# A change to a kernel

A Trainium2 kernel in raw Bass. Each change is traced through the code before it is run; then its result is given, and at the end why.

## The inputs

From the reference program:

~~~python
D_MODEL = 1024
BATCH = 1
SEQ = 256
DEPTH = 2
GRID_W = 64
CTX_LEN = 256
MLA_HEADS = 8
MLA_NOPE = 64
MLA_ROPE = 32
MLA_V = 64
MLA_Q_LORA = 256
MLA_KV_LORA = 128
MLA_SCALE = (MLA_NOPE + MLA_ROPE) ** -0.5
NA_HEADS = 4
NA_HEAD_DIM = 64
NA_WIN_R = 8
NA_WIN_C = 16
NA_COL_BLOCK = 16
NA_KEY_COLS = 32
NA_SCALE = NA_HEAD_DIM ** -0.5
FT_GROUPS = 4
FT_GROUP_DIM = 64
N_EXPERTS = 16
N_GROUPS = 4
EXPERTS_PER_GROUP = N_EXPERTS // N_GROUPS
TOP_K = 2
EXPERT_FF = 256
ROPE_THETA = 10000.0
NORM_EPS = 1e-6
Q_BLOCK = 128
NEG_INF = -1e30
N_BRANCH = 3
MLA_WIDTH = MLA_HEADS * MLA_V
NA_WIDTH = NA_HEADS * NA_HEAD_DIM
FT_WIDTH = FT_GROUPS * FT_GROUP_DIM
IN_SPLITS = (MLA_Q_LORA, MLA_KV_LORA, MLA_ROPE, NA_WIDTH, NA_WIDTH, NA_WIDTH, FT_WIDTH)
IN_WIDTH = sum(IN_SPLITS)
kernel_name = 'hybrid_mla_natten_fnet_groupmoe_block'
_drawn_inputs = setup_inputs
def setup_inputs(seed: int = 0) -> dict:
    key = jax.random.key(seed)
    ks = jax.random.split(key, 32)
    cnt = [0]
    def nrm(shape, scale):
        k = ks[cnt[0]]
        cnt[0] += 1
        return jax.random.normal(k, shape, jnp.float32) * scale
    D = D_MODEL
    L = DEPTH
    return {
        'x': nrm((BATCH, SEQ, D), 1.0),
        'c': nrm((BATCH, D), 1.0),
        'ctx': nrm((BATCH, CTX_LEN, D), 1.0),
        'c_ctx': nrm((D,), 1.0),
        'w_ada': nrm((L, D, 6 * D), 0.5 * D ** -0.5),
        'b_ada': nrm((L, 6 * D), 0.02),
        'norm1_g': 1.0 + nrm((L, D), 0.05),
        'norm2_g': 1.0 + nrm((L, D), 0.05),
        'w_in': nrm((L, D, IN_WIDTH), D ** -0.5),
        'q_norm_g': 1.0 + nrm((L, MLA_Q_LORA), 0.05),
        'w_q_up': nrm((L, MLA_Q_LORA, MLA_HEADS * (MLA_NOPE + MLA_ROPE)), MLA_Q_LORA ** -0.5),
        'kv_norm_g': 1.0 + nrm((L, MLA_KV_LORA), 0.05),
        'w_kv_up': nrm((L, MLA_KV_LORA, MLA_HEADS * (MLA_NOPE + MLA_V)), MLA_KV_LORA ** -0.5),
        'na_rpb': nrm((L, NA_HEADS, 2 * NA_WIN_R - 1, 2 * NA_WIN_C - 1), 0.1),
        'w_gate': nrm((L, D, N_BRANCH * D), D ** -0.5),
        'b_gate': nrm((L, N_BRANCH * D), 0.02),
        'w_br_mla': nrm((L, MLA_WIDTH, D), MLA_WIDTH ** -0.5),
        'w_br_na': nrm((L, NA_WIDTH, D), NA_WIDTH ** -0.5),
        'w_br_ft': nrm((L, FT_WIDTH, D), FT_WIDTH ** -0.5),
        'w_out': nrm((L, D, D), D ** -0.5),
        'router_w': nrm((D, N_EXPERTS), D ** -0.5),
        'router_bias': nrm((N_EXPERTS,), 0.01),
        'w_e_gate': nrm((L, N_EXPERTS, D, EXPERT_FF), D ** -0.5),
        'w_e_up': nrm((L, N_EXPERTS, D, EXPERT_FF), D ** -0.5),
        'w_e_down': nrm((L, N_EXPERTS, EXPERT_FF, D), EXPERT_FF ** -0.5),
        'final_norm_g': 1.0 + nrm((D,), 0.05),
    }
def setup_inputs(seed=0):
    import zlib
    import numpy as np
    out = dict(_drawn_inputs(seed))
    spreads = {}
    factors = {'q_norm_g': 6.754, 'kv_norm_g': 8.0, 'na_rpb': 8.0, 'b_gate': 5.925}
    for name, (base, spread) in spreads.items():
        noise = np.random.default_rng([zlib.crc32(name.encode()), seed]).standard_normal(out[name].shape)
        drawn = base * np.exp(spread * noise) if base else spread * noise
        out[name] = jnp.asarray(drawn.astype(out[name].dtype))
    for name, factor in factors.items():
        out[name] = (out[name] * factor).astype(out[name].dtype)
    return out
~~~

## The kernel

This version passes the check below. Parts that the changes do not touch are left out, as marked.

~~~python
from contextlib import ExitStack
import concourse.bass as bass
from concourse import mybir
import numpy as np
F32 = mybir.dt.float32
F32R = mybir.dt.float32r
ALU = mybir.AluOpType
ACT = mybir.ActivationFunctionType
AX = mybir.AxisListType.X
P = 128
D = 1024
KB = D // P
S_LAT = 256
S_CTX = 256
T = S_LAT + S_CTX
DEPTH = 2
# ... lines 17 to 21 left out
FT_G, FT_D = 4, 64
# ... lines 23 to 25 left out
EPS = 1e-6
# ... lines 27 to 30 left out
CH = 2048
CW = 256
N_ADA = MOD * P // CW
N_IN = 6
N_UP = 2
N_MERGE = D // CW
# ... lines 37 to 41 left out
N_MIX = N_IN + N_UP + 4 * N_MERGE + N_OUT
# ... lines 43 to 49 left out
def build(nc, wts, xin, vecs, rope, dft, biases, out):
    ctx = ExitStack()
    with ctx:
# ... lines 53 to 75 left out
        rinv = place("rinv", [P, T], F32)
        vec = place("vec", [P, V_ALL], F32)
        ident = place("ident", [P, P], F32)
        ones = place("ones", [P, P], F32)
        eps = place("eps", [P, 8], F32)
# ... lines 81 to 84 left out
        rs = place("rs", [P, T // P], F32)
# ... lines 86 to 89 left out
        before = place("before", [P, P], F32)
# ... lines 91 to 115 left out
        fpq = [place("fpq", [P, 512], F32, A0 + 89 * K1), rinv]
# ... lines 117 to 125 left out
        xtok = place("xtok", [P, 4, D], F32, A0)
        htok_hi = place("htok_hi", [P, 4, D], F32R, A0 + 16 * K1)
        htok_lo = place("htok_lo", [P, 4, D], F32R, A0 + 32 * K1)
        hu = place("hu", [P, 5, D], F32, A0 + 4 * K1)
        yring = place("yring", [P, 2, D], F32, A0 + 24 * K1)
        yt = place("yt", [P, 4, D], F32, A0 + 4 * K1)
        tq = place("tq", [P, 2, T], F32, A0 + 24 * K1)
        rows_back = place("rows_back", [P, 2 * CW], F32, A0 + 28 * K1)
        yl_hi = place("yl_hi", [P, D], F32R, A0 + 20 * K1)
        yl_lo = place("yl_lo", [P, D], F32R, A0)
# ... lines 136 to 139 left out
        shrow = [place(f"shrow{st}", [P, D], F32, A0 + (64, 84)[st] * K1) for st in range(2)]
        perm = place("perm", [P, 4, 2 * P], F32R, A0 + 56 * K1)
        permT = place("permT", [P, T], F32R, A0 + 60 * K1)
        zeros = place("zeros", [P, D], F32, A0 + 64 * K1)
# ... lines 144 to 149 left out
        sh4 = place("sh4", [P, D], F32R, A0 + 74 * K1)
# ... lines 151 to 174 left out
        o_of = [nc.alloc_sbuf_tensor_at(f"o_sp{l}", [P, KB, 2, T], F32R, offset=A0 - 64 * l) for l in range(DEPTH)]
        by_slot = nc.dram_tensor("by_slot", [7 * P, D], F32).ap()
        gates_by_slot = nc.dram_tensor("gates_by_slot", [7 * P, 4], F32).ap()
        y_by_slot = [nc.dram_tensor(f"y_by_slot{l}", [(6 - 2 * l) * P + 1, D], F32).ap() for l in range(DEPTH)]
        shift_by_stream = nc.dram_tensor("shift_by_stream", [2, D], F32).ap()
        bank = [ctx.enter_context(nc.psum_tensor(f"bank{i}", [P, 512], F32)) for i in range(8)]
        def sem(name):
            return ctx.enter_context(nc.semaphore(name))
        full = [sem(f"bank_full{i}") for i in range(8)]
        free = [sem(f"bank_free{i}") for i in range(8)]
        raw_full = [[sem(f"raw_full{i}_{a}") for a in range(2)] for i in range(RAW + 2)]
# ... lines 186 to 193 left out
        cst_in = [sem(f"cst_in{l}") for l in range(DEPTH)]
        nab_in = [sem(f"nab_in{l}") for l in range(DEPTH)]
        consts = sem("consts")
        cs_done = sem("cs_done")
        xc_done = sem("xc_done")
        z_done = sem("z_done")
        stream_done = sem("stream_done")
        rs_done = sem("rs_done")
        shw_done = sem("shw_done")
        sh2_done = sem("sh2_done")
        sh4_clear = sem("sh4_clear")
        lrow_done = sem("lrow_done")
        slot_i_done = sem("slot_i_done")
        zeros_done = sem("zeros_done")
# ... lines 208 to 230 left out
        sum_done = sem("sum_done")
# ... lines 232 to 270 left out
        of_chunk = [[] for _ in range(8)]
        def results(n, banks=None, chunk=False):
            got = []
            for i in range(n):
# ... lines 275 to 277 left out
                got.append((b, held[b]))
                if chunk:
                    of_chunk[b].append(held[b])
# ... lines 281 to 284 left out
        def items(l):
            got = []
            for h in range(HEADS):
                got.append(("mla", h, 0, 0, T // P))
                if l == 0:
                    got.append(("mla", h, S_LAT, S_LAT, S_CTX // P))
            got.sort(key=lambda it: (it[1] // 2, it[2], it[1]))
            na = []
            for h in range(NA_HEADS):
                na.append(("na", h, 0, 0, T // P))
                if l == 0:
                    na.append(("na", h, S_LAT, S_LAT, S_CTX // P))
            na.sort(key=lambda it: (it[1] // 2, it[2], it[1]))
            return got + na
        norm0 = results(2, chunk=True)
        plan = []
        for l in range(DEPTH):
            s = {"norm1": norm0 if l == 0 else results(2, [4, 5], chunk=True)}
# ... lines 303 to 307 left out
            s["qup"], s["kup"], s["vup"], s["ftp"], s["fto"] = [], [], [], [], []
# ... lines 309 to 318 left out
            s["vup"] += results(3) + results(1, chunk=True)
            its = items(l)
            s["S"] = [results(2, [2 * (i % 2), 2 * (i % 2) + 1]) for i in range(len(its))]
            s["PT"] = [results(nk // 2, [4, 5] if nk > 2 else [4 + i % 2]) for i, (_, _, _, _, nk) in enumerate(its)]
# ... lines 323 to 329 left out
            s["merge"] = []
            for j in range(N_MERGE):
                gate, lead = results(6, chunk=True), results(2, chunk=True)
                c0, c1 = results(1, chunk=True) + results(1), results(2, chunk=True)
                s["merge"].append({"gate": gate, "br": [[lead[0]] + c0, [lead[1]] + c1]})
            s["shift"] = results(1, [6])[0]
            s["sh4"] = results(2, [6, 6]) if l == 0 else []
            s["norm2"] = results(1, [6], chunk=True)
# ... lines 338 to 358 left out
            for p, units in enumerate(shares):
                for a, u_ in enumerate(units):
                    s["Y"][u_] = results(2, [4 + 2 * a, 5 + 2 * a] if len(units) == 2 else
                                         [4 + 2 * ((len(shares) - 1 - p) % 2), 5 + 2 * ((len(shares) - 1 - p) % 2)], chunk=True)
            s["gx"] = [results(1, [3])[0] for i in range(2 * KB)]
            s["back"] = [results(1, [(0, 3, 6, 7, 2, 1)[m % 6]])[0] for m in range(KB)]
            s["ada_back"] = results(1, [7], chunk=True) if l == 0 else []
            plan.append(s)
        last_norm = results(2, [4, 5], chunk=True)
        n_early = 4
        pairs = [((0, p), (0, 4 + p)) for p in range(n_early)]
        rest = [(0, c) for c in range(8, N_ADA)] + [(1, c) for c in range(N_ADA)]
        pairs += [(rest[i], rest[i + 1]) for i in range(0, len(rest), 2)]
        ada = [at_ for pair in pairs for at_ in pair]
        groups = [[m] for m in range(n_early)]
        for n in (4, 4, 4, 2, 4, 2):
            groups.append([groups[-1][-1] + 1 + r for r in range(n)])
# ... lines 376 to 382 left out
        halves_at = {(l, i): [at_ for at_, j in zip(attended[l], plan[l]["ada_at"]) if j == i]
                     for l in range(DEPTH) for i in plan[l]["ada_at"]}
        group_at = {at_: group_of[m][0] for at_, got in halves_at.items() for m, half in got
                    if half == 1 and m == groups[group_of[m][0]][-1]}
        first = {}
# ... lines 388 to 393 left out
        n_dram = DEPTH * N_ADA
        for l in range(DEPTH):
            n_step = plan[l]["n_step"]
            first["in", l] = n_split
            first["moe", l] = n_split + N_MIX
            home += [n_dram + i for i in range(N_MIX)]
            e0 = n_dram + N_MIX
            for i in range(n_step):
                at_ = [(l, i // 4, e0 + 3 * (i % 4) + a) for a in range(3)]
                home += at_[:2]
                if i > 0:
                    home.append(down_at)
                down_at = at_[2]
            home.append(down_at)
# ... lines 408 to 411 left out
            merge = [("mix", s) for s in range(n_split + N_IN + N_UP, n_split + N_MIX)]
            experts = [("mix", s) for s in range(n_split + N_MIX, n_end)]
            if l == 0:
                uses += mix_in
                stream += mix_in + in_attention + merge
            else:
                in_back = [("ada", 2 * m + a) for m in groups[g_back] for a in range(2)]
                uses += in_back + mix_in
                stream += mix_in[0:2] + in_back + mix_in[2:] + merge[0:1] + in_attention + merge[1:]
            uses += in_attention + merge + in_routing + experts
# ... lines 422 to 431 left out
        wide_ring = [(first["moe", l] + (40, 5)[l], first["moe", l] + 3 * plan[l]["n_step"]) for l in range(DEPTH)]
        while len(ring_slot) < len(stream):
# ... lines 434 to 436 left out
            if r and r[0] % 7 < 2:
                ring_slot.append(RAW + r[0] % 7)
            else:
                ring_slot.append(min(range(RAW), key=lambda slot_: turn_of_use[held_by[slot_]]))
                held_by[ring_slot[-1]] = stream[p]
        ring_turn, ring_prev, last_in = [], [], {}
        for p, slot_ in enumerate(ring_slot):
            ring_prev.append(last_in.get(slot_))
            ring_turn.append(ring_slot[:p].count(slot_))
            last_in[slot_] = p
        def in_halves(p):
            kind, n = stream[p]
            return kind == "mix" and any(first["moe", l] <= n < first["moe", l] + 3 * plan[l]["n_step"] for l in range(DEPTH))
# ... lines 450 to 458 left out
        def group_bank(g):
            return 6 + g % 2 if g < n_early else plan[0]["warm"][0][0] if g in g_route else 7
        def group_rows(g):
            return rows0[:, g % 2, :] if g < n_early else rows_back[:] if g == g_back else rows[:, g % 2, :]
        def up_chunk(l, i):
            return first["moe", l] + (3 * i - 1 if i else 0)
        def down_chunk(l, i):
            return first["moe", l] + min(3 * i + 4, 3 * plan[l]["n_step"] - 1)
        def step_halves(l, i):
            got = []
            if i < plan[l]["n_step"]:
# ... lines 470 to 473 left out
        def units_of(l, i):
            return plan[l]["shares"][i // 4]
# ... lines 476 to 489 left out
        def _(sp):
# ... lines 491 to 531 left out
        def _(pool):
            nc.gpsimd.memset(ident[:], 0.0).then_inc(consts, 1)
            nc.gpsimd.memset(ones[:], 1.0).then_inc(consts, 1)
            nc.gpsimd.memset(eps[:, 0:1], EPS).then_inc(consts, 1)
# ... lines 536 to 544 left out
            nc.gpsimd.iota(eps[:, 1:4], pattern=[[P, 3]], base=P, channel_multiplier=0,
# ... lines 546 to 555 left out
            for l in range(DEPTH):
# ... lines 557 to 565 left out
                nc.gpsimd.tensor_copy(k[64:128, 1:HEADS, :], k[64:128, 0:1, :].to_broadcast([64, HEADS - 1, T]))\
                  .then_inc(kcopy_done, 1)
                nt, ns = (4, 2) if l == 0 else (2, 1)
                L = plan[l]
                n_unit = L["n_unit"]
                if l == 0:
# ... lines 572 to 577 left out
                    for a in range(DEPTH):
# ... lines 579 to 623 left out
        def _(act):
            n_sq = [0]
            n_norm = [0]
# ... lines 627 to 644 left out
            def root(res, n, width):
                b, was = res
                act.wait_ge(full[b], nth(b, was))
                ins = nc.scalar.activation(rinv[:, 0:n], bank[b][:, 0:n], ACT.Sqrt, bias=eps[:, 0:1], scale=1.0 / width)
                ins.then_inc(free[b], 1)
                return ins
            def preload(func):
                nc.scalar.activation(junk[:, 0:1], eps[:, 0:1], func)
            def norm_root(res, nt):
                act.wait_ge(sum_done, n_norm[0])
                nc.scalar.activation(rs[:, 0:nt // P], bank[res[0][0]][:, 0:nt // P], ACT.Sqrt, bias=eps[:, 0:1],
                                     scale=1.0 / D).then_inc(free[res[0][0]], 1)
            def block_square(kb, nt):
                if kb >= 2:
                    act.wait_ge(acc_done, acc_from(n_norm[0]) + max(kb - 2, 1))
                nc.scalar.activation(sq[:, kb % 2, 0:nt], x[:, kb, 0:nt], ACT.Square).then_inc(nsq_done, 1)
                if kb == KB - 1:
                    n_norm[0] += 1
# ... lines 663 to 671 left out
            def copies(l, nt):
                n0 = l * KB
                for kb in range(KB):
# ... lines 675 to 687 left out
                    for st in range(nt // S_LAT):
                        c = slice(st * S_LAT, (st + 1) * S_LAT)
                        ins = nc.scalar.activation(h_of[l][0][:, place_of(l, kb), c], tmp[:, kb % 2, c], ACT.Identity,
                                                   bias=mod[:, l, kb, st:st + 1])
# ... lines 692 to 694 left out
            def token_block(l, kb, nt):
                b, was = plan[l]["tok"][kb]
# ... lines 697 to 703 left out
            act.wait_ge(consts, 4)
            preload(ACT.Sqrt)
            for kb in range(KB):
                if kb % 2 == 0:
                    act.wait_ge(x_in[kb // 2], 16)
                block_square(kb, T)
            norm_root(norm0, T)
            copies(0, T)
            for l in range(DEPTH):
                nq = T if l == 0 else S_LAT
                L = plan[l]
                s0 = first["in", l]
                lay = l * V_LAYER
                if l > 0:
                    norm_root(L["norm1"], T)
                    act.wait_ge(y_put[1], 16 * ((plan[0]["n_unit"] - 1) // 2))
                    copies(l, T)
                high(s0 + 2)
                chunk_done(s0 + 1)
                for i, (b, was) in enumerate(L["qlat"]):
                    nc.scalar.copy(lat[:, i, 0:nq], bank[b][:, 0:nq]).then_inc(lat_done, 1)
                    square(bank[b][:, 0:nq])
                    act.wait_ge(sq_done, n_sq[0])
                    act.sem_inc(free[b], 1)
# ... lines 728 to 732 left out
                act.sem_inc(free[b], 1)
# ... lines 734 to 737 left out
                for i, (b, was) in enumerate(L["naq"]):
                    nc.scalar.activation(naq[:, i, 0:nq], bank[b][:, 0:nq], ACT.Identity, scale=NA_SCALE).then_inc(free[b], 1)
                act.wait_ge(latn_done, 3 * l + 2)
                root(L["kvss"][0], T, KV_LORA)
                preload(ACT.Exp)
# ... lines 743 to 787 left out
                for i in (0, 2):
                    b, was = L["vup"][i]
# ... lines 790 to 792 left out
                n0 = 0 if l == 0 else len(plan[0]["items"])
                o0 = 4 if l == 0 else 4 + len(plan[0]["items"]) // 2 + 2
                def softmax(i):
                    kind, h, q0, k0, nk = its[i]
                    for qb in range(2):
                        b, was = L["S"][i][qb]
                        act.wait_ge(max_done, 2 * (n0 + i) + qb + 1)
                        nc.scalar.activation(prob[:, i % 2, qb, 0:nk * P], bank[b][:, 0:nk * P], ACT.Exp,
                                             bias=smx[:, i % 2, 2 + qb:3 + qb], scale=1.0,
# ... lines 802 to 831 left out
                preload(ACT.Sigmoid)
                half_high(2 * s0 + 19)
                s = s0 + N_IN + N_UP
                for j in range(N_MERGE):
                    M = L["merge"][j]
                    for a in range(3):
# ... lines 838 to 840 left out
                        for c in range(2):
                            b, was = M["gate"][2 * a + c]
# ... lines 843 to 845 left out
                            nc.scalar.activation(g3[:, a, c, 0:nq], bank[b][:, 0:nq], ACT.Sigmoid,
                                                 bias=vec[:, col:col + 1]).then_inc(free[b], 1)
                    for c in range(2):
                        half_high(2 * s + 4 + c)
                        act.wait_ge(m_done, 2 * (N_MERGE * l + j) + c + 1)
                        nc.scalar.copy(m_of[l][0][:, 2 * j + c, 0:nq], g3[:, 0, c, 0:nq]).then_inc(mhi_done, 1)
                    s += 1
                preload(ACT.Sqrt)
                nt, ns = nq // P, nq // S_LAT
                for j in range(N_OUT):
                    if j > 0:
                        block_squares(L["out"][j - 1], (2 * j - 2, 2 * j - 1), nq)
                    if j < N_OUT - 2:
                        half_high(2 * s + 4)
# ... lines 860 to 871 left out
                b, was = L["lrow"][0]
                act.wait_ge(full[b], nth(b, was))
                act.wait_ge(mlo_done, 2 * N_MERGE * (l + 1))
                nc.scalar.copy(lrow[:, 0:nq], bank[b][:, 0:nq]).then_inc(lrow_done, 1)
                act.wait_ge(lrow_done, l + 1)
                act.sem_inc(free[b], 1)
                act.wait_ge(sum_done, n_norm[0])
                nc.scalar.activation(rs[:, 0:nt], bank[L["norm2"][0][0]][:, 0:nt], ACT.Sqrt, bias=eps[:, 0:1],
                                     scale=1.0 / D).then_inc(rs_done, 1)
                preload(ACT.Sigmoid)
                act.wait_ge(z_done, l + 1)
                nc.scalar.activation(rt[:, 0, 0:nt, :], rt[:, 1, 0:nt, :], ACT.Sigmoid).then_inc(sc_done, 1)
                token_block(l, KB - 2, nt)
                token_block(l, KB - 1, nt)
                for b, was in L["tok"][KB - 2:]:
                    act.wait_ge(free[b], was + 1)
                for t in range(nt):
                    nc.scalar.activation(htok_hi[:, t, :], xtok[:, t, :], ACT.Identity, scale=rs[:, t:t + 1])\
                      .then_inc(htok_done, 1)
                preload(ACT.Silu)
# ... lines 892 to 899 left out
                for r in range(KB // 2):
# ... lines 901 to 904 left out
                    else:
                        for kb in (2 * r, 2 * r + 1):
                            ins = nc.scalar.activation(h_hi[:, kb, 0:2 * P], bank[b][:, kb % 2 * 2 * P:kb % 2 * 2 * P + 2 * P],
                                                       ACT.Identity, bias=mod[:, l, 24 + kb, 0:1])
# ... lines 909 to 914 left out
                i0 = 0 if l == 0 else plan[0]["n_step"]
# ... lines 916 to 919 left out
                def extra_high(n):
# ... lines 921 to 926 left out
                    (nc.scalar.copy(to, got) if ns == 2 else
                     nc.scalar.activation(to, got, ACT.Identity, bias=mod[:, l, 24 + n % KB, 0:1]))\
# ... lines 929 to 949 left out
                for i in range(n_step + 1):
                    hs = step_halves(l, i)
                    blocks = turned_at(l, i)
                    if i == n_step:
                        rows_high()
                        preload(ACT.Sqrt)
# ... lines 956 to 981 left out
                n_after = T if l + 1 < DEPTH else S_LAT
                for m, (b, was) in enumerate(L["back"]):
# ... lines 984 to 986 left out
                    nc.scalar.activation(sq[:, m % 2, 0:n_after], x[:, m, 0:n_after], ACT.Square).then_inc(nsq_done, 1)
                    if m == 5:
                        more(hs[0])
                    if m == KB - 1:
                        more(hs[1])
                n_norm[0] += 1
            norm_root(last_norm, S_LAT)
        @block.vector
        def _(dve):
            n_link = [0]
            def link(ins):
                n_link[0] += 1
                ins.then_inc(chain, 1)
                dve.wait_ge(chain, n_link[0])
# ... lines 1001 to 1011 left out
            def gather_square(n, kb, nt):
                dve.wait_ge(nsq_done, KB * n + kb + 1)
                if kb > 1:
                    dve.wait_ge(acc_done, acc_from(n) + kb - 1)
                nc.vector.tensor_tensor(rinv[:, 0:nt], sq[:, 0, 0:nt] if kb == 1 else rinv[:, 0:nt], sq[:, kb % 2, 0:nt],
                                        ALU.add).then_inc(acc_done, 1)
            def spread(res, nt):
                b, was = res[0]
                n = nt // P
                dve.wait_ge(free[b], was + 1)
                link(nc.vector.reciprocal(rs[:, 0:n], rs[:, 0:n]))
                nc.vector.tensor_tensor(rinv[:, 0:nt].rearrange("p (t k) -> p t k", k=P),
                                        ident[:].rearrange("p (o k) -> p o k", o=1).to_broadcast([P, n, P]),
                                        rs[:, 0:n].rearrange("p (t o) -> p t o", o=1).to_broadcast([P, n, P]), ALU.mult)\
                  .then_inc(spread_done, 1)
            def norm(l, nt):
                res = plan[l]["norm1"]
                spread(res, nt)
                b, was = res[1]
                n0 = l * KB
                def scaled(kb):
                    if l == 0 and kb % 2 == 0:
                        modulated(kb // 2)
                        coefficients(0, 0, kb, kb + 2)
                    if kb == 0:
# ... lines 1037 to 1046 left out
                def lower(kb):
                    dve.wait_ge(hf_done, n0 + kb + 1)
                    dve.wait_ge(hhi_done, n0 + kb + 1)
                    for st in range(nt // S_LAT):
                        c = slice(st * S_LAT, (st + 1) * S_LAT)
                        ins = nc.vector.scalar_tensor_tensor(
                            out=h_of[l][1][:, place_of(l, kb), c], in0=tmp[:, kb % 2, c], scalar=mod[:, l, kb, st:st + 1],
                            in1=h_of[l][0][:, place_of(l, kb), c].bitcast(F32), op0=ALU.add, op1=ALU.subtract)
# ... lines 1055 to 1075 left out
                dve.sem_inc(free[b], 1)
            def modulated(g):
                dve.wait_ge(ada_turned, g + 1)
                b = group_bank(g)
                if g < n_early:
                    for a, (l, c) in enumerate(pairs[g]):
                        o = l * V_LAYER + V_BADA + 2 * c
                        ins = nc.vector.tensor_tensor(mod[:, l, 2 * c:2 * c + 2, :],
                                                      bank[b][:, 4 * a:4 * a + 4].rearrange("p (m s) -> p m s", s=2),
                                                      vec[:, o:o + 2].rearrange("p (m o) -> p m o", o=1)
                                                      .to_broadcast([P, 2, 2]), ALU.add)
                else:
# ... lines 1088 to 1090 left out
                    for r in range(n):
                        ins = nc.vector.tensor_tensor(
                            mod[:, l, 2 * c + 4 * r:2 * c + 4 * r + 4, :],
                            bank[b][:, 0:8 * n].rearrange("p (a w) -> p a w", w=2 * n)[:, :, 2 * r:2 * r + 2],
                            vec[:, o + 4 * r:o + 4 * r + 4].rearrange("p (a o) -> p a o", o=1).to_broadcast([P, 4, 2]), ALU.add)
                ins.then_inc(ada_mod, 1)
            def coefficients(l, which, k0, k1):
                o = l * V_LAYER + V_N1 + 8 * which
                dve.wait_ge(ada_mod, k1 // 2 if (l, which) == (0, 0) else g_route[0] + 1 if which == 0 else ada_upto[l])
                link(nc.vector.scalar_tensor_tensor(
                    out=coef[:, l, which, k0:k1, :], in0=mod[:, l, 24 * which + 8 + k0:24 * which + 8 + k1, :], scalar=1.0,
                    in1=vec[:, o + k0:o + k1].rearrange("p (k s) -> p k s", s=1).to_broadcast([P, k1 - k0, 2]),
                    op0=ALU.add, op1=ALU.mult))
            dve.wait_ge(consts, 4)
            link(nc.vector.tensor_tensor(pick[:], ident[:, 0:N_EXP], ident[:, 32:32 + N_EXP], ALU.add))
            link(nc.vector.tensor_tensor(pick[:], pick[:], ident[:, 64:64 + N_EXP], ALU.add))
            nc.vector.tensor_tensor(pick[:], pick[:], ident[:, 96:96 + N_EXP], ALU.add).then_inc(pick_done, 1)
# ... lines 1108 to 1112 left out
            for l in range(DEPTH):
                nq = T if l == 0 else S_LAT
                L = plan[l]
                s0 = first["in", l]
                lay = l * V_LAYER
                if l > 0:
# ... lines 1119 to 1121 left out
                    dve.sem_inc(free[plan[0]["ada_back"][0][0]], 1)
# ... lines 1123 to 1127 left out
                link(nc.vector.tensor_tensor(tmp[0:64, 1, :], bank[b][64:128, :], rp[64:128, 1, :], ALU.mult))
                dve.sem_inc(free[b], 1)
                nc.vector.tensor_tensor(k[64:128, 0, :], tmp[0:64, 0, :], tmp[0:64, 1, :], ALU.add)\
# ... lines 1131 to 1134 left out
                link(nc.vector.reciprocal(rinv[:, 0:nq], rinv[:, 0:nq]))
                dve.wait_ge(lat_done, 3 * l + 3)
                for i in range(2):
                    nc.vector.scalar_tensor_tensor(out=lat[:, i, 0:nq], in0=lat[:, i, 0:nq],
                                                   scalar=vec[:, lay + V_QG + i:lay + V_QG + i + 1],
                                                   in1=rinv[:, 0:nq], op0=ALU.mult, op1=ALU.mult)\
# ... lines 1141 to 1150 left out
                nc.vector.scalar_tensor_tensor(out=lat[:, 2, :], in0=lat[:, 2, :],
                                               scalar=vec[:, lay + V_KVG:lay + V_KVG + 1],
                                               in1=rinv[:], op0=ALU.mult, op1=ALU.mult).then_inc(latn_done, 1)
# ... lines 1154 to 1261 left out
                for j in range(N_MERGE):
                    M = L["merge"][j]
# ... lines 1264 to 1266 left out
                    def gated(a, c):
                        bg, wasg = M["gate"][2 * a + c]
                        dve.wait_ge(free[bg], wasg + 1)
                        b, was = M["br"][c][a]
                        nc.vector.tensor_tensor(g3[:, a, c, 0:nq], g3[:, a, c, 0:nq], bank[b][:, 0:nq], ALU.mult)\
                          .then_inc(free[b], 1)
                    def merged(c):
                        for a in range(3):
                            b, was = M["br"][c][a]
                            dve.wait_ge(free[b], was + 1)
                        link(nc.vector.tensor_tensor(g3[:, 0, c, 0:nq], g3[:, 0, c, 0:nq], g3[:, 1, c, 0:nq], ALU.add))
                        nc.vector.tensor_tensor(g3[:, 0, c, 0:nq], g3[:, 0, c, 0:nq], g3[:, 2, c, 0:nq], ALU.add)\
# ... lines 1279 to 1288 left out
                    b, was = M["br"][0][2]
# ... lines 1290 to 1303 left out
                link(nc.vector.tensor_scalar(over[:, :, 3], past_of[:], 0.125, None, ALU.mult))
                if ns == 2:
                    link(nc.vector.tensor_copy(sh2[:, :, 0:2], mod[:, l, 24:32, :]))
                    nc.vector.tensor_tensor(sh2[:, :, 2:4], mod[:, l, 24:32, :], sh2[:, :, 0:2].bitcast(F32), ALU.subtract)\
                      .then_inc(sh2_done, 1)
                for st in range(2):
                    link(nc.vector.tensor_tensor(
                        shw[:, st], vec[:, V_RW:V_RW + KB * N_EXP].rearrange("p (k e) -> p k e", e=N_EXP),
                        mod[:, l, 24:32, st:st + 1].to_broadcast([P, KB, N_EXP]), ALU.mult))
                nc.vector.tensor_reduce(shift[:], shw[:].rearrange("p s k e -> p s e k"), AX, ALU.add).then_inc(shw_done, 1)
                n_norm = 2 * l + 1
                for j in range(N_OUT):
                    if 1 <= j:
                        for kb in (2 * j - 2, 2 * j - 1):
                            if kb > 0:
                                gather_square(n_norm, kb, nq)
                    if j < N_OUT - 2:
                        half_low(2 * s + 4)
                    for c in range(2):
# ... lines 1323 to 1327 left out
                        for st in range(ns):
                            t = slice(st * S_LAT, (st + 1) * S_LAT)
                            ins = nc.vector.scalar_tensor_tensor(
                                out=x[:, 2 * j + c, t], in0=bank[b][:, t], scalar=mod[:, l, 16 + 2 * j + c, st:st + 1],
                                in1=x[:, 2 * j + c, t], op0=ALU.mult, op1=ALU.add)
# ... lines 1333 to 1347 left out
                dve.sem_inc(x_done, 1)
# ... lines 1349 to 1354 left out
                    return v.rearrange("p t (g e) -> p t g e", e=PER_GRP)
                def over_t(v):
                    return v.rearrange("p (o e) -> p o e", o=1).to_broadcast([P, nt, v.shape[-1]])
                def tt(o, a, b_, op):
                    link(nc.vector.tensor_tensor(o, a, b_, op))
                def total(o, i):
                    link(nc.vector.tensor_reduce(o, i, AX, ALU.add))
                dve.wait_ge(rs_done, l + 1)
                link(nc.vector.reciprocal(rs[:, 0:nt], rs[:, 0:nt]))
                dve.sem_inc(free[L["norm2"][0][0]], 1)
                b, was = L["logit"][0]
                dve.wait_ge(full[b], nth(b, was))
                tt(R(1), bank[b][:, 0:nt * N_EXP].rearrange("p (t e) -> p t e", e=N_EXP),
                   rs[:, 0:nt].rearrange("p (t o) -> p t o", o=1).to_broadcast([P, nt, N_EXP]), ALU.mult)
                dve.sem_inc(free[b], 1)
                by_stream = R(1).rearrange("p (s t) e -> p s t e", s=ns)
                nc.vector.tensor_tensor(by_stream, by_stream, shift[:, 0:ns, :].rearrange("p s (o e) -> p s o e", o=1)
                                        .to_broadcast([P, ns, nt // ns, N_EXP]), ALU.add).then_inc(z_done, 1)
                dve.wait_ge(sc_done, l + 1)
                tt(R(1), R(0), over_t(vec[:, V_RB:V_RB + N_EXP]), ALU.add)
                sel, pr = G(R(1)), pairs6[:, 0:nt]
                nc.vector.tensor_tensor(pr[:, :, :, 0:3], sel[:, :, :, 0:3], sel[:, :, :, 1:4], ALU.add)
                nc.vector.tensor_tensor(pr[:, :, :, 3:5], sel[:, :, :, 0:2], sel[:, :, :, 2:4], ALU.add)
                tt(pr[:, :, :, 5:6], sel[:, :, :, 0:1], sel[:, :, :, 3:4], ALU.add)
                link(nc.vector.tensor_reduce(H(6, 0, 4), pr[:, :, :, 0:6], AX, ALU.max))
                def beaten(o, v):
                    vi = v.rearrange("p t (i o) -> p t i o", o=1).to_broadcast([P, nt, 4, 4])
                    vj = v.rearrange("p t (o j) -> p t o j", o=1).to_broadcast([P, nt, 4, 4])
                    nc.vector.tensor_tensor(wins[:, 0:nt, :, 0:4], vj, vi, ALU.is_gt)
                    tt(wins[:, 0:nt, :, 4:8], vj, vi, ALU.is_equal)
                    tt(wins[:, 0:nt, :, 4:8], wins[:, 0:nt, :, 4:8],
                       lower_of[:].rearrange("p (o i) j -> p o i j", o=1).to_broadcast([P, nt, 4, 4]), ALU.mult)
# ... lines 1387 to 1392 left out
                of_group = gm.rearrange("p t (g o) -> p t g o", o=1).to_broadcast([P, nt, N_GRP, PER_GRP])
# ... lines 1394 to 1403 left out
                def groups_by(v, n):
                    return v.rearrange("p (o g) -> p o g", o=1).to_broadcast([P, n, 4])
                def stt(out, in0, scalar, in1, op0, op1):
                    return nc.vector.scalar_tensor_tensor(out=out, in0=in0, scalar=scalar, in1=in1, op0=op0, op1=op1)
                if l == 0:
                    tt(over[:, :, 0:3], count.rearrange("p (g o) -> p g o", o=1).to_broadcast([P, 4, 3]),
                       eps[:, 1:4].rearrange("p (o i) -> p o i", o=1).to_broadcast([P, 4, 3]), ALU.is_gt)
                    total(key, over[:])
                    link(nc.vector.tensor_reduce(most[:, 0:1], key, AX, ALU.max))
                    nc.vector.tensor_scalar(once, key, most[:, 0:1], -2.0, ALU.is_equal, ALU.mult)
                    link(stt(chosen, key, most[:, 0:1], past_of[:], ALU.is_equal, ALU.mult))
                    nc.vector.tensor_reduce(group_of_step[:, 0:1], chosen, AX, ALU.max).then_inc(gx_done, 1)
                    tt(key2, key, once, ALU.add)
                    link(nc.vector.tensor_reduce(most2[:, 0:1], key2, AX, ALU.max))
                    nc.vector.tensor_scalar(twice, key2, most2[:, 0:1], -2.0, ALU.is_equal, ALU.mult)
                    link(stt(chosen2, key2, most2[:, 0:1], past_of[:], ALU.is_equal, ALU.mult))
                    nc.vector.tensor_tensor(key3, key2, twice, ALU.add)
                    nc.vector.tensor_tensor(both, once, twice, ALU.add)
                    tt(second, twice, once, ALU.is_lt)
                    singles = over[:, :, 0:2]
                    nc.vector.tensor_tensor(singles, key3.rearrange("p (g o) -> p g o", o=1).to_broadcast([P, 4, 2]),
                                            unit_no[:, 0:2, 0].rearrange("p (o i) -> p o i", o=1).to_broadcast([P, 4, 2]), ALU.is_ge)
                    nc.vector.tensor_reduce(group_of_step[:, 1:2], chosen2, AX, ALU.max)
                    link(stt(H(12, 0, 4), over_t(both), -float(P), rank, ALU.mult, ALU.is_le))
                    nc.vector.tensor_tensor(over4[:], singles.rearrange("p (o g) i -> p o g i", o=1).to_broadcast([P, 4, 4, 2]),
                                            lower_of[:].rearrange("p h (g o) -> p h g o", o=1).to_broadcast([P, 4, 4, 2]), ALU.mult)
                    ins = stt(H(12, 4, 4), over_t(second), 2.0 * P, rank, ALU.mult, ALU.add)
                    ins.then_inc(free[b], 1)
                    dve.wait_ge(free[b], was + 1)
                    nc.vector.tensor_reduce(ahead[:], over4[:].rearrange("p h g i -> p h (g i)"), AX, ALU.add)
                    link(stt(at_unit, second, -2.0, both, ALU.mult, ALU.add))
                    nc.vector.tensor_tensor(H(12, 4, 4), H(12, 4, 4), gm, ALU.mult)
                    tt(at_unit, at_unit, ahead[:], ALU.add)
                    link(stt(H(12, 0, 4), over_t(at_unit), 4.0, H(12, 0, 4), ALU.add, ALU.mult))
                    tt(H(12, 0, 4), H(12, 0, 4), gm, ALU.mult)
                    link(stt(H(12, 0, 4), H(12, 0, 4), float(P), H(12, 4, 4), ALU.mult, ALU.add))
                else:
                    link(stt(key, count, float(P), frac, ALU.is_gt, ALU.add))
                    link(nc.vector.tensor_reduce(most[:, 0:1], key, AX, ALU.max))
                    nc.vector.tensor_scalar(once, key, most[:, 0:1], None, ALU.is_equal)
                    nc.vector.tensor_scalar(second, key, most[:, 0:1], None, ALU.is_lt)
                    link(stt(chosen, key, most[:, 0:1], past_of[:], ALU.is_equal, ALU.mult))
# ... lines 1446 to 1448 left out
                    link(stt(at_unit, ahead[:], -float(P), first_of[:], ALU.mult, ALU.add))
                    link(stt(at_unit, at_unit, 2.0 * P, second, ALU.add, ALU.mult))
                    nc.vector.tensor_tensor(H(12, 0, 4), over_t(at_unit), rank, ALU.add).then_inc(free[b], 1)
                    dve.wait_ge(free[b], was + 1)
                    tt(H(12, 0, 4), H(12, 0, 4), gm, ALU.mult)
                nc.vector.tensor_reduce(slot[:, 0:nt], H(12, 0, 4), AX, ALU.add).then_inc(slot_done, 1)
# ... lines 1455 to 1461 left out
                nc.vector.tensor_scalar(slot_y[:, 0:nt], slot[:, 0:nt], float(last * P), None, ALU.min).then_inc(slot_i_done, 1)
                if l == 0:
                    link(nc.vector.tensor_tensor(gx9[:], ahead[:, 1:4].rearrange("p (o g) -> p o g", o=1).to_broadcast([P, 3, 3]),
                                                 unit_no[:], ALU.is_gt))
                    link(nc.vector.tensor_reduce(gxf[:, 0:3], gx9[:], AX, ALU.add))
# ... lines 1467 to 1470 left out
                for t in range(nt):
                    dve.wait_ge(htok_done, t0 + t + 1)
                    nc.vector.scalar_tensor_tensor(out=htok_lo[:, t, :], in0=xtok[:, t, :], scalar=rs[:, t:t + 1],
# ... lines 1474 to 1512 left out
                for t in range(nt):
                    (stt(xtok[:, t, :], xtok[:, t, :], rs[:, t:t + 1], shrow[t // 2][:], ALU.mult, ALU.add) if ns == 2 else
                     nc.vector.tensor_scalar(xtok[:, t, :], xtok[:, t, :], rs[:, t:t + 1], None, ALU.mult))                        .then_inc(hrows_done, 1)
                i0 = 0 if l == 0 else plan[0]["n_step"]
# ... lines 1517 to 1553 left out
                def onto_x(m, b, was):
                    dve.wait_ge(full[b], nth(b, was))
                    for st in range(nq // S_LAT):
                        t = slice(st * S_LAT, (st + 1) * S_LAT)
                        ins = nc.vector.scalar_tensor_tensor(
                            out=x[:, m, t], in0=bank[b][:, t], scalar=mod[:, l, 40 + m, st:st + 1],
                            in1=x[:, m, t], op0=ALU.mult, op1=ALU.add)
                    ins.then_inc(free[b], 1)
                for i in range(n_step + 1):
# ... lines 1563 to 1578 left out
                    if i == 0:
                        modulated(g_route[l])
                        dve.wait_ge(ada_mod, g_route[l] + 1)
                        dve.sem_inc(free[L["warm"][0][0]], 1)
# ... lines 1583 to 1606 left out
                n_after = T if l + 1 < DEPTH else S_LAT
                dve.wait_ge(ada_mod, g_route[l] + 1)
                for m in range(KB):
                    onto_x(m, *L["back"][m])
                    if m >= 2 and m % 2 == 0:
# ... lines 1612 to 1615 left out
                        nc.vector.tensor_tensor(tq[:, r % 2, 0:n_after], sq[:, 0, 0:n_after], sq[:, 1, 0:n_after], ALU.add)\
                          .then_inc(tq_done, 1)
                for b, was in L["back"][-2:]:
                    dve.wait_ge(free[b], was + 1)
                dve.sem_inc(x_done, 1)
                dve.sem_inc(moe_end, 1)
                more(hs[0])
                more(hs[1])
            spread(last_norm, S_LAT)
            b, was = last_norm[1]
            dve.wait_ge(spread_used, DEPTH + 1)
            for kb in range(KB):
                nc.vector.scalar_tensor_tensor(out=x[:, kb, 0:S_LAT], in0=x[:, kb, 0:S_LAT],
                                               scalar=vec[:, V_FN + kb:V_FN + kb + 1], in1=bank[b][:, 0:S_LAT],
                                               op0=ALU.mult, op1=ALU.mult).then_inc(y_done, 1)
        @block.tensor
        def _(pe):
# ... lines 1633 to 1641 left out
            def sums(res, n_blocks, nt):
# ... lines 1643 to 1651 left out
                pe.sem_inc(full[b], 1)
            def norm_sum(res, n, nt):
# ... lines 1654 to 1656 left out
                parts = (rinv,) if n == 0 else (rinv, sq[:, 0, :], sq[:, 1, :])
# ... lines 1658 to 1664 left out
                ins.then_inc(sum_done, 1)
            def unread(b, n):
                for _ in range(n):
                    nc.tensor.matmul(bank[b][:, 0:256], ident[:], x[:, 0, 0:256], start=True, stop=True)
            def norm_spread(res, n, nt):
# ... lines 1670 to 1675 left out
                nc.tensor.matmul(bank[res[1][0]][:, 0:nt], ones[:], rinv[:, 0:nt], start=True, stop=True)\
# ... lines 1677 to 1696 left out
            def condition_half(m, half):
# ... lines 1698 to 1703 left out
                for l_ in range(DEPTH):
                    if (m, half) == attended[l_][0]:
                        pe.wait_ge(free[plan[l_]["ada"][0]], plan[l_]["ada"][1])
# ... lines 1707 to 1729 left out
            for n in range(1, 7):
                pe.wait_ge(acc_done, n)
                nc.tensor.matmul(bank[7][:, 0:256], ident[:], x[:, 0, 0:256], start=True, stop=True)
            norm_sum(norm0, 0, T)
# ... lines 1734 to 1736 left out
            for l in range(DEPTH):
# ... lines 1738 to 2043 left out
                sums_of(sq[:, 1, :]).then_inc(sum_done, 1)
# ... lines 2045 to 2260 left out
                ins.then_inc(sum_done, 1)
# ... lines 2262 to 2267 left out
def _chunks(i):
    got = [_over_width(i["w_ada"][l]) for l in range(DEPTH)]
    for l in range(DEPTH):
# ... lines 2271 to 2285 left out
        gate = _over_width(i["w_gate"][l]).reshape(3, N_MERGE, P, CH)
        br = _over_width(np.concatenate([i["w_br_mla"][l], i["w_br_na"][l], i["w_br_ft"][l]], 0))
# ... lines 2288 to 2297 left out
def _vectors(i):
# ... lines 2299 to 2303 left out
    cols.append(np.tile(i["router_bias"][None], (P, 1)))
# ... lines 2305 to 2317 left out
def _dft_tables():
# ... lines 2319 to 2323 left out
    scale = 1.0 / np.sqrt(S_LAT * FT_D)
# ... lines 2325 to 2358 left out
~~~

## The check

Each version is built for the chip and then run in the instruction-level simulator with its race detector on. The run must end, and the outputs must be finite and agree with the reference within bounds. A version can fail by a data race, a semaphore race, a deadlock, NaN or inf, wrong values, a read of memory that it has not written, or a refusal by the build. The simulator fills memory that was never written with NaN and refuses most reads of bytes that still belong to an earlier tile.

## Change 1, to the kernel above

~~~diff
--- before.py
+++ after.py
@@ -198,7 +198,6 @@
         xc_done = sem("xc_done")
         z_done = sem("z_done")
         stream_done = sem("stream_done")
-        rs_done = sem("rs_done")
         shw_done = sem("shw_done")
         sh2_done = sem("sh2_done")
         sh4_clear = sem("sh4_clear")
@@ -650,10 +649,6 @@
                 return ins
             def preload(func):
                 nc.scalar.activation(junk[:, 0:1], eps[:, 0:1], func)
-            def norm_root(res, nt):
-                act.wait_ge(sum_done, n_norm[0])
-                nc.scalar.activation(rs[:, 0:nt // P], bank[res[0][0]][:, 0:nt // P], ACT.Sqrt, bias=eps[:, 0:1],
-                                     scale=1.0 / D).then_inc(free[res[0][0]], 1)
             def block_square(kb, nt):
                 if kb >= 2:
                     act.wait_ge(acc_done, acc_from(n_norm[0]) + max(kb - 2, 1))
@@ -707,7 +702,6 @@
                 if kb % 2 == 0:
                     act.wait_ge(x_in[kb // 2], 16)
                 block_square(kb, T)
-            norm_root(norm0, T)
             copies(0, T)
             for l in range(DEPTH):
                 nq = T if l == 0 else S_LAT
@@ -715,7 +709,6 @@
                 s0 = first["in", l]
                 lay = l * V_LAYER
                 if l > 0:
-                    norm_root(L["norm1"], T)
                     act.wait_ge(y_put[1], 16 * ((plan[0]["n_unit"] - 1) // 2))
                     copies(l, T)
                 high(s0 + 2)
@@ -850,7 +843,6 @@
                         act.wait_ge(m_done, 2 * (N_MERGE * l + j) + c + 1)
                         nc.scalar.copy(m_of[l][0][:, 2 * j + c, 0:nq], g3[:, 0, c, 0:nq]).then_inc(mhi_done, 1)
                     s += 1
-                preload(ACT.Sqrt)
                 nt, ns = nq // P, nq // S_LAT
                 for j in range(N_OUT):
                     if j > 0:
@@ -875,10 +867,6 @@
                 nc.scalar.copy(lrow[:, 0:nq], bank[b][:, 0:nq]).then_inc(lrow_done, 1)
                 act.wait_ge(lrow_done, l + 1)
                 act.sem_inc(free[b], 1)
-                act.wait_ge(sum_done, n_norm[0])
-                nc.scalar.activation(rs[:, 0:nt], bank[L["norm2"][0][0]][:, 0:nt], ACT.Sqrt, bias=eps[:, 0:1],
-                                     scale=1.0 / D).then_inc(rs_done, 1)
-                preload(ACT.Sigmoid)
                 act.wait_ge(z_done, l + 1)
                 nc.scalar.activation(rt[:, 0, 0:nt, :], rt[:, 1, 0:nt, :], ACT.Sigmoid).then_inc(sc_done, 1)
                 token_block(l, KB - 2, nt)
@@ -990,7 +978,6 @@
                     if m == KB - 1:
                         more(hs[1])
                 n_norm[0] += 1
-            norm_root(last_norm, S_LAT)
         @block.vector
         def _(dve):
             n_link = [0]
@@ -1015,18 +1002,22 @@
                     dve.wait_ge(acc_done, acc_from(n) + kb - 1)
                 nc.vector.tensor_tensor(rinv[:, 0:nt], sq[:, 0, 0:nt] if kb == 1 else rinv[:, 0:nt], sq[:, kb % 2, 0:nt],
                                         ALU.add).then_inc(acc_done, 1)
-            def spread(res, nt):
-                b, was = res[0]
+            def inverse_root(res, no, n):
+                b, was = res
+                dve.wait_ge(sum_done, no + 1)
+                link(nc.vector.tensor_scalar(rs[:, 0:n], bank[b][:, 0:n], D * EPS, -0.5, ALU.add, ALU.mult))
+                dve.sem_inc(free[b], 1)
+            def spread(res, no, nt):
                 n = nt // P
-                dve.wait_ge(free[b], was + 1)
-                link(nc.vector.reciprocal(rs[:, 0:n], rs[:, 0:n]))
-                nc.vector.tensor_tensor(rinv[:, 0:nt].rearrange("p (t k) -> p t k", k=P),
-                                        ident[:].rearrange("p (o k) -> p o k", o=1).to_broadcast([P, n, P]),
-                                        rs[:, 0:n].rearrange("p (t o) -> p t o", o=1).to_broadcast([P, n, P]), ALU.mult)\
+                inverse_root(res[0], no, n)
+                nc.vector.scalar_tensor_tensor(
+                    out=rinv[:, 0:nt].rearrange("p (t k) -> p t k", k=P),
+                    in0=ident[:].rearrange("p (o k) -> p o k", o=1).to_broadcast([P, n, P]), scalar=float(D) ** 0.5,
+                    in1=rs[:, 0:n].rearrange("p (t o) -> p t o", o=1).to_broadcast([P, n, P]), op0=ALU.mult, op1=ALU.mult)\
                   .then_inc(spread_done, 1)
             def norm(l, nt):
                 res = plan[l]["norm1"]
-                spread(res, nt)
+                spread(res, 2 * l, nt)
                 b, was = res[1]
                 n0 = l * KB
                 def scaled(kb):
@@ -1359,9 +1350,8 @@
                     link(nc.vector.tensor_tensor(o, a, b_, op))
                 def total(o, i):
                     link(nc.vector.tensor_reduce(o, i, AX, ALU.add))
-                dve.wait_ge(rs_done, l + 1)
-                link(nc.vector.reciprocal(rs[:, 0:nt], rs[:, 0:nt]))
-                dve.sem_inc(free[L["norm2"][0][0]], 1)
+                inverse_root(L["norm2"][0], 2 * l + 1, nt)
+                link(nc.vector.tensor_scalar(rs[:, 0:nt], rs[:, 0:nt], float(D) ** 0.5, None, ALU.mult))
                 b, was = L["logit"][0]
                 dve.wait_ge(full[b], nth(b, was))
                 tt(R(1), bank[b][:, 0:nt * N_EXP].rearrange("p (t e) -> p t e", e=N_EXP),
@@ -1621,7 +1611,7 @@
                 dve.sem_inc(moe_end, 1)
                 more(hs[0])
                 more(hs[1])
-            spread(last_norm, S_LAT)
+            spread(last_norm, 2 * DEPTH, S_LAT)
             b, was = last_norm[1]
             dve.wait_ge(spread_used, DEPTH + 1)
             for kb in range(KB):
~~~

### Trace

1. Hunks in order.
 - Semaphore `rs_done` is removed.
 - ScalarE's `norm_root` is removed. It read bank `res[0][0]`, wrote `rs[:, 0:nt//P]` and incremented that bank's `free`.
 - Its calls for `norm0`, for layer 1's `norm1` and for `last_norm` are removed.
 - `preload(ACT.Sqrt)` before the `N_OUT` loop is removed.
 - The norm2 root on ScalarE is removed, with its `sum_done` wait, its `rs_done` increment and `preload(ACT.Sigmoid)`.
 - VectorE gains `inverse_root(res, no, n)`, which reads the bank, writes `rs` and increments `free`.
 - `spread` takes `no`, drops the reciprocal and writes `rinv` with a factor `float(D) ** 0.5`. `norm` passes `2 * l`.
 - Norm2 calls `inverse_root(L["norm2"][0], 2 * l + 1, nt)`, then multiplies `rs` by `float(D) ** 0.5`.
 - The last spread passes `2 * DEPTH`.

2. Semaphore counts: does each new `sum_done` wait name the right norm? PE increments once per norm. `no + 1` gives 1 for norm0, 2 for layer 0 norm2, 3 for layer 1 norm1, 4 for layer 1 norm2, and 5 for last_norm with `no` = 4. ScalarE's old waits used `n_norm[0]`, which becomes 1 after the eight `block_square` calls of norm0 and 3 after layer 0's `back` loop. The numbers agree.

3. Bank release: for norm1, the old ScalarE activation gave +1 on `free[b]`. The new `dve.sem_inc(free[b], 1)` gives the same +1. For norm2 the increment was already on VectorE, and `inverse_root` now makes it once. The increment is a sequencer instruction, so could it fire before the bank is read? `link` has `ins.then_inc(chain, 1)` and `dve.wait_ge(chain, n_link[0])` before it, so the read has completed. Closed by `link`.

4. RAW on `rs`: `inverse_root` writes `rs` under `link`, and `scalar_tensor_tensor` in `spread` reads it afterwards. In norm2 the second `tensor_scalar` is linked too. The Trainium skill's page on VectorE warns that its DRAIN does not protect a same-engine read after write; the chain wait does.

5. Is the earlier reader of `rs` finished when VectorE rewrites it for the next norm? ScalarE reads `rs[:, t:t + 1]` in `htok_hi` and increments `htok_done`. VectorE waits `dve.wait_ge(htok_done, t0 + t + 1)` for each t before `htok_lo`. The next rewrite is later in VectorE's program. Inside norm2, ScalarE's `htok_hi` comes after its wait on `z_done`, whose VectorE increment follows both linked writes of `rs`. Ordered.

6. Waits lost by ScalarE: it no longer waits on `sum_done` before `copies` or before the sigmoid. The sigmoid still has `act.wait_ge(z_done, l + 1)`, and VectorE reaches that increment only after `sum_done` ≥ 2l+2. So the later overwrites of `sq`, which PE reads in the norm sums, are still behind it. In `copies`, the activations read `tmp`, which VectorE fills after `spread`; the wait at the head of the loop is left out, and `lower` shows the `hf_done` handshake. PE's read of `rinv` in `norm_sum` precedes `ins.then_inc(sum_done, 1)`, which VectorE now waits on directly before `spread` writes `rinv`. No open race is visible. The removed `preload` calls touched only `junk` and `eps`; table loads before an activation are placed by the compiler.

7. Operand rules: `tensor_scalar` has one PSUM input, `bank[b][:, 0:n]`, with an fp32 SBUF output and two immediates. The `spread` instruction has `ident` and `rs`, both in SBUF and both whole-partition tiles starting at partition 0, broadcast to `[P, n, P]` as before. VectorE may read PSUM. Legal.

8. Arithmetic: does `inverse_root` compute an inverse root? The line is `tensor_scalar(rs[:, 0:n], bank[b][:, 0:n], D * EPS, -0.5, ALU.add, ALU.mult)`. The two ops are add, then mult, so `rs = (S + 0.001024) * -0.5`, with S the sum of squares over D. The old result was `1 / sqrt(S/1024 + 1e-6)`, which equals `32 * (S + 0.001024)` raised to the power -0.5. The factor `float(D) ** 0.5` = 32 fits only that power. No later line takes a root or a reciprocal of `rs` now, because both were removed.

9. Size for norm1, layer 0: `x` is standard normal, so S is about 1024 and `rs` about -512. With the factor 32 it is about -16384 where about 1 is wanted. `h` then has magnitude about 1.6e4. The low-rank q and kv paths are renormalised by the unchanged `root` on ScalarE. The neighbourhood values, the Fourier branch and the rotary key are not. Softmax subtracts a maximum (`bias=smx`), so it stays finite, and sigmoid saturates. The merged and output-projected result keeps a scale of thousands, and `x` becomes about 1e3 to 1e4.

10. Size for norm2, layer 0: with `x` near 2e3, S is near 4e9 and `rs` near -2e9, or -6.5e10 after the factor 32. The `htok_hi` tile is `x * rs`, about 1e14. Router logits are this large, and sigmoid turns them into 0 or 1. Every value is still finite here, but the routing is already wrong.

11. Experts, layer 0: gate and up projections are about 1e14 each, and `preload(ACT.Silu)` shows a silu on the gate. Positive gates times up give about 1e28, and the down projection keeps that scale. `onto_x` adds it times `mod`, so `x` reaches about 1e27.

12. Norm1 of layer 1: `nc.scalar.activation(sq[:, m % 2, 0:n_after], x[:, m, 0:n_after], ACT.Square)` squares about 1e27, giving 1e54 or more against an fp32 limit of 3.4e38. That is inf. The estimate leaves margin: any `x` above 1.8e19 overflows, eight decades below it. S is then inf, `rs` is -inf, and `spread` multiplies zeros of `ident` by it: `0 * -inf` is NaN. `rinv` carries that NaN through PE's `ones` matmul into all of layer 1 and the output.

13. Could something fail earlier? Routing in layer 0 still sees finite comparisons with tie breaks through `lower_of`, so its slots stay whole numbers of the same kind. Layer 1's routing on NaN comes after the inf. The weight normalisation lines are left out. An unseen wait on `rs_done` elsewhere cannot be judged.

14. Weighing: synchronisation and operand rules close on the printed lines. The multiplication by -0.5 in place of a power is certain on every schedule. Its effect grows until the layer 1 squares overflow. The forecast is inf and NaN, with finite wrong values as the alternative should the growth stay below the threshold.

Verdict before the run: it produces NaN or inf (chance of passing: 2 in 100).

### Result

The version produced NaN or inf.

~~~text
NonfiniteError: dt.float32@x_49_set:[[4096, 128], [1, 512]]_acted has 65536 nonfinite elements, 100%
~~~

## Trying a fix

Step 8 found it: `inverse_root` multiplies the biased sum by -0.5. The 65536 elements, `[[4096, 128], [1, 512]]`, are one 512-column block of `x`, whose rows hold 8 * 512 = 4096. That width suits the layer 0 squares of step 12. The second operation has to be a power.

~~~diff
--- before.py
+++ after.py
@@ -1006,5 +1006,5 @@
                 b, was = res
                 dve.wait_ge(sum_done, no + 1)
-                link(nc.vector.tensor_scalar(rs[:, 0:n], bank[b][:, 0:n], D * EPS, -0.5, ALU.add, ALU.mult))
+                link(nc.vector.tensor_scalar(rs[:, 0:n], bank[b][:, 0:n], D * EPS, -0.5, ALU.add, ALU.pow))
                 dve.sem_inc(free[b], 1)
             def spread(res, no, nt):
~~~

With a power, `rs` is `(S + 0.001024) ** -0.5`, and the factor 32, applied in both `spread` and norm2, gives the old `1 / sqrt(S / 1024 + 1e-6)`. The base is positive, so the result is finite. Semaphore counts and operands stay as traced. What remains is a refused power operation, rounding that tips a routing choice, or a race in left-out lines that the early stop hid. These weigh little. Chance of passing: 88 in 100.

The patched version was refused by the build.

~~~text
DOES NOT COMPILE: (TensorScalarPtr: I-4266)Source Kernel "kernel:"File "kernel.py",line 1008 [INTERNAL_ERROR] [NCC_IXCG864] ISA check failed
 6# 0x0000561AC479559B in bin/walrus_driver
[cut]
~~~

### A second try, on top of the first

The first try's cause stands, since step 8 needs a power, but its patch fell short: the build refuses it before the simulator runs. The trace is cut and names no rule. It says TensorScalarPtr, line 1008, `ISA check failed`. Counting from the hunk header `+1002` puts line 1008 on the `tensor_scalar` of `inverse_root`. That instruction built with `ALU.mult`, same operands and immediates, so `ALU.pow` is what is refused. The root must come from operations that VectorE already uses. Halving the sum of s and (S + D * EPS) / s converges for every positive start. Starting at S / 64 + 16, ten rounds suffice for mean squares up to thousands; a reciprocal follows. `rinv[:, 0:n]` can hold the quotient: its squares are read before `sum_done`, and `spread` overwrites it next. Returning the root to ScalarE would undo the change.

~~~diff
--- before.py
+++ after.py
@@ -1006,5 +1006,13 @@
                 b, was = res
                 dve.wait_ge(sum_done, no + 1)
-                link(nc.vector.tensor_scalar(rs[:, 0:n], bank[b][:, 0:n], D * EPS, -0.5, ALU.add, ALU.pow))
+                link(nc.vector.tensor_scalar(rs[:, 0:n], bank[b][:, 0:n], 0.5 * float(D) ** -0.5, 0.5 * float(D) ** 0.5,
+                                             ALU.mult, ALU.add))
+                for _ in range(10):
+                    link(nc.vector.reciprocal(rinv[:, 0:n], rs[:, 0:n]))
+                    link(nc.vector.scalar_tensor_tensor(out=rinv[:, 0:n], in0=bank[b][:, 0:n], scalar=D * EPS,
+                                                        in1=rinv[:, 0:n], op0=ALU.add, op1=ALU.mult))
+                    link(nc.vector.tensor_tensor(rs[:, 0:n], rs[:, 0:n], rinv[:, 0:n], ALU.add))
+                    link(nc.vector.tensor_scalar(rs[:, 0:n], rs[:, 0:n], 0.5, None, ALU.mult))
+                link(nc.vector.reciprocal(rs[:, 0:n], rs[:, 0:n]))
                 dve.sem_inc(free[b], 1)
             def spread(res, no, nt):
~~~

Every operation is of a kind that the kernel already builds, each has at most one PSUM input, and `link` orders each step. The result is the positive inverse root, finite and accurate to fp32 rounding; the factor 32 stays right. New risks are a left-out use of `rinv` after norm2's `sum_done`, a higher `chain` count, and PSUM being read for longer, though before `free[b]` rises. A race hidden by the first fault also remains possible. Chance of passing: 80 in 100.

The patched version passed the check.

The run bears out that iterated halving gives the inverse root within the bounds; the patched version was not run on a chip. It cures the fault and keeps the root on VectorE, but gives up the change's single instruction for 42 and holds the bank longer. "`spread` overwrites it next" is false for norm2, which calls `inverse_root` without `spread`; that `rinv` is free there was a guess at left-out lines.

## Why change 1 failed

The deciding rule comes from the code: the ops applied must yield (S/1024 + 1e-6) to the power -0.5. Before the change, `ACT.Sqrt` with `scale=1.0 / D` and bias `eps`, followed by `nc.vector.reciprocal`, computed that. The build sets a second limit: it refuses the power in this `tensor_scalar`, under a rule that it does not name. A chip would be harmed by the failing version too, since its VectorE would apply the same add and multiply.

The trace in hindsight. The forecast was right. Step 8 decided it, and step 12 followed it to an overflow in the squares of `x`. The result settles that the growth does reach a nonfinite value, the doubt left in step 14. The magnitudes in steps 9 to 11 were estimates over partly left-out branch and expert lines, and step 6 leaned on a left-out wait inside the loop of `copies`. The patched version's pass shows no race from the waits that ScalarE lost. The NaN that step 12 expects from `0 * -inf` was not shown: the run stopped at an activation, likely the square itself.

To carry over. When a square root and reciprocal are folded into one two-op VectorE instruction, evaluate both ops on a typical number and compare with the removed formula, including any constant such as sqrt(D) moved elsewhere. Then follow the wrong scale through each squaring and product to see whether it stays finite. Check as well that the build accepts the op that the formula needs.
